# Earlier transposition of the first stick-breaking key pages, moved into the gaps between the feed-forward blocks and the mixer

A Trainium2 kernel in raw Bass, reviewed for correctness before it was run.

## The reference

~~~python
import jax, jax.numpy as jnp
from jax import lax
import numpy as np
D_MODEL = 1024
BATCH = 1
SEQ = 256
DEPTH = 2
DEC_BATCH = 8
DEC_SEQ = 8
PAST_LEN = 2048
PAGE_SIZE = 128
GLA_HEADS = 4
GLA_DK = 64
GLA_DV = 128
GLA_RANK = 16
GLA_TAU = 16.0
GLA_CHUNK = 64
SB_HEADS = 4
SB_DIM = 64
SB_BLOCK = 128
SB_BIAS_INIT = -8.0
CONV_CH = 256
CONV_WIDTH = 31
D_FF = 2816
EPS = 1e-6
GLA_QK = GLA_HEADS * GLA_DK
GLA_V = GLA_HEADS * GLA_DV
SB_W = SB_HEADS * SB_DIM
MIX_WIDTH = GLA_V + SB_W + CONV_CH
IN_SIZES = (GLA_QK, GLA_QK, GLA_V, GLA_V, GLA_RANK, SB_W, SB_W, SB_W, 2 * CONV_CH)
IN_COLS = sum(IN_SIZES)
kernel_name = "hymba_gla_stickbreak_conformer_macaron_step"
def rms_norm(x, g):
    xf = x.astype(jnp.float32)
    y = xf * lax.rsqrt(jnp.mean(xf * xf, axis=-1, keepdims=True) + EPS)
    return (y * g.astype(jnp.float32)).astype(x.dtype)
def layer_norm(x, g, b):
    xf = x.astype(jnp.float32)
    mu = jnp.mean(xf, axis=-1, keepdims=True)
    xc = xf - mu
    y = xc * lax.rsqrt(jnp.mean(xc * xc, axis=-1, keepdims=True) + EPS)
    return (y * g.astype(jnp.float32) + b.astype(jnp.float32)).astype(x.dtype)
def half_ffn(x, g_pre, g_post, w_gate, w_up, w_down):
    h = rms_norm(x, g_pre)
    f = (jax.nn.silu(h @ w_gate) * (h @ w_up)) @ w_down
    return x + 0.5 * rms_norm(f, g_post)
def gla_chunked(q, k, v, log_a, s0):
    B, T, H, dk = q.shape
    dv = v.shape[-1]
    C = min(GLA_CHUNK, T)
    n = -(-T // C)
    pad = n * C - T
    padt = lambda a: jnp.pad(a.astype(jnp.float32), ((0, 0), (0, pad), (0, 0), (0, 0)))
    to_chunks = lambda a: padt(a).reshape(B, n, C, H, a.shape[-1]).transpose(1, 0, 3, 2, 4)
    qs, ks, vs, as_ = to_chunks(q), to_chunks(k), to_chunks(v), to_chunks(log_a)
    tri = jnp.tril(jnp.ones((C, C), dtype=bool))
    def step(S, inp):
        qc, kc, vc, ac = inp
        b = jnp.cumsum(ac, axis=2)
        o_inter = jnp.einsum('bhtk,bhkv->bhtv', qc * jnp.exp(b), S)
        diff = b[:, :, :, None, :] - b[:, :, None, :, :]
        decay = jnp.exp(jnp.where(tri[:, :, None], diff, -jnp.inf))
        attn = jnp.einsum('bhtk,bhsk,bhtsk->bhts', qc, kc, decay)
        o = o_inter + jnp.einsum('bhts,bhsv->bhtv', attn, vc)
        b_last = b[:, :, -1:, :]
        S_new = jnp.exp(b_last[:, :, 0, :])[..., None] * S + jnp.einsum(
            'bhsk,bhsv->bhkv', kc * jnp.exp(b_last - b), vc)
        return S_new, o
    S, o = lax.scan(step, s0.astype(jnp.float32), (qs, ks, vs, as_))
    o = o.transpose(1, 0, 3, 2, 4).reshape(B, n * C, H, dv)[:, :T]
    return o, S
def stick_breaking(q, k, v, bias, q_pos, k_pos):
    B, Tq, H, d = q.shape
    qb = min(SB_BLOCK, Tq)
    nb = -(-Tq // qb)
    pad = nb * qb - Tq
    q = jnp.pad(q, ((0, 0), (0, pad), (0, 0), (0, 0)))
    q_pos = jnp.pad(q_pos, (0, pad), constant_values=-1)
    qs = q.reshape(B, nb, qb, H, d).transpose(1, 0, 2, 3, 4)
    ps = q_pos.reshape(nb, qb)
    scale = d ** -0.5
    kf = k.astype(jnp.float32)
    vf = v.astype(jnp.float32)
    bf = bias.astype(jnp.float32)[None, :, None, None]
    def block(args):
        qblk, pblk = args
        z = jnp.einsum('bqhd,bkhd->bhqk', qblk.astype(jnp.float32), kf) * scale + bf
        mask = (k_pos[None, :] < pblk[:, None])[None, None]
        log_1mb = jnp.where(mask, jax.nn.log_sigmoid(-z), 0.0)
        tail = lax.cumsum(log_1mb, axis=3, reverse=True) - log_1mb
        w = jnp.where(mask, jnp.exp(jax.nn.log_sigmoid(z) + tail), 0.0)
        return jnp.einsum('bhqk,bkhd->bqhd', w, vf)
    out = lax.map(block, (qs, ps))
    out = out.transpose(1, 0, 2, 3, 4).reshape(B, nb * qb, H, d)[:, :Tq]
    return out
def causal_dwconv(u, buf, w, b):
    C = u.shape[-1]
    full = jnp.concatenate([buf.astype(u.dtype), u], axis=1)
    y = lax.conv_general_dilated(full, w[:, None, :].astype(u.dtype), window_strides=(1,), padding='VALID',
                                 dimension_numbers=('NWC', 'WIO', 'NWC'), feature_group_count=C)
    return y + b, full[:, -(CONV_WIDTH - 1):]
def mixer(h, past_k, past_v, s0, buf, past_len, p):
    B, T, _ = h.shape
    z = h @ p['w_in']
    offs = np.cumsum(IN_SIZES)[:-1].tolist()
    gq, gk, gv, gg, glr, sq, sk, sv, cu = jnp.split(z, offs, axis=-1)
    q = gq.reshape(B, T, GLA_HEADS, GLA_DK) * (GLA_DK ** -0.5)
    k = gk.reshape(B, T, GLA_HEADS, GLA_DK)
    v = gv.reshape(B, T, GLA_HEADS, GLA_DV)
    log_a = (jax.nn.log_sigmoid((glr @ p['gla_w_a2'] + p['gla_b_a']).astype(jnp.float32)) / GLA_TAU)
    log_a = log_a.reshape(B, T, GLA_HEADS, GLA_DK)
    o_gla, s_new = gla_chunked(q, k, v, log_a, s0)
    o_gla = rms_norm(o_gla, p['gla_norm'].reshape(GLA_HEADS, GLA_DV)).reshape(B, T, GLA_V)
    o_gla = (o_gla * jax.nn.silu(gg.astype(jnp.float32))).astype(h.dtype)
    q_sb = sq.reshape(B, T, SB_HEADS, SB_DIM)
    k_new = sk.reshape(B, T, SB_HEADS, SB_DIM)
    v_new = sv.reshape(B, T, SB_HEADS, SB_DIM)
    k_all = jnp.concatenate([past_k.astype(k_new.dtype), k_new], axis=1)
    v_all = jnp.concatenate([past_v.astype(v_new.dtype), v_new], axis=1)
    q_pos = past_len + jnp.arange(T, dtype=jnp.int32)
    k_pos = jnp.arange(past_len + T, dtype=jnp.int32)
    o_sb = stick_breaking(q_sb, k_all, v_all, p['sb_bias'], q_pos, k_pos).reshape(B, T, SB_W).astype(h.dtype)
    a, gate = jnp.split(cu, 2, axis=-1)
    u = a * jax.nn.sigmoid(gate)
    y, buf_new = causal_dwconv(u, buf, p['conv_w'], p['conv_b'])
    y = jax.nn.silu(layer_norm(y, p['conv_norm_g'], p['conv_norm_b'])).astype(h.dtype)
    mix = jnp.concatenate([o_gla, o_sb, y], axis=-1)
    return mix @ p['w_out'], k_new, v_new, s_new, buf_new
def decoder_layer(x, past_k, past_v, s0, buf, past_len, p):
    x = half_ffn(x, p['ffn1_norm_pre'], p['ffn1_norm_post'], p['ffn1_w_gate'], p['ffn1_w_up'], p['ffn1_w_down'])
    m, k_new, v_new, s_new, buf_new = mixer(rms_norm(x, p['mix_norm_pre']), past_k, past_v, s0, buf, past_len, p)
    x = x + rms_norm(m, p['mix_norm_post'])
    x = half_ffn(x, p['ffn2_norm_pre'], p['ffn2_norm_post'], p['ffn2_w_gate'], p['ffn2_w_up'], p['ffn2_w_down'])
    return x, k_new, v_new, s_new, buf_new
def setup_inputs(seed: int = 0) -> dict:
    key = jax.random.key(seed)
    keys = jax.random.split(key, 32)
    f32 = jnp.float32
    nrm = lambda i, shape, scale: jax.random.normal(keys[i], shape, f32) * scale
    gain = lambda i, shape: 1.0 + 0.02 * jax.random.normal(keys[i], shape, f32)
    n_pages = PAST_LEN // PAGE_SIZE
    n_used = DEC_BATCH * n_pages
    n_pool = n_used + (n_used + 3) // 4
    page_table = jax.random.permutation(keys[4], n_pool)[:n_used].reshape(DEC_BATCH, n_pages).astype(jnp.int32)
    L, D, F = DEPTH, D_MODEL, D_FF
    return {
        'x_prompt': nrm(0, (BATCH, SEQ, D), 1.0),
        'x_sample': nrm(1, (DEC_BATCH, DEC_SEQ, D), 1.0),
        'cache_sb_k': nrm(2, (L, n_pool, PAGE_SIZE, SB_HEADS, SB_DIM), 1.0),
        'cache_sb_v': nrm(3, (L, n_pool, PAGE_SIZE, SB_HEADS, SB_DIM), 1.0),
        'page_table': page_table,
        'state_gla': nrm(5, (L, DEC_BATCH, GLA_HEADS, GLA_DK, GLA_DV), 1.0),
        'state_conv': nrm(6, (L, DEC_BATCH, CONV_WIDTH - 1, CONV_CH), 0.5),
        'ffn1_norm_pre': gain(7, (L, D)),
        'ffn1_norm_post': gain(8, (L, D)),
        'ffn1_w_gate': nrm(9, (L, D, F), D ** -0.5),
        'ffn1_w_up': nrm(10, (L, D, F), D ** -0.5),
        'ffn1_w_down': nrm(11, (L, F, D), F ** -0.5),
        'mix_norm_pre': gain(12, (L, D)),
        'mix_norm_post': gain(13, (L, D)),
        'w_in': nrm(14, (L, D, IN_COLS), D ** -0.5),
        'gla_w_a2': nrm(15, (L, GLA_RANK, GLA_QK), GLA_RANK ** -0.5),
        'gla_b_a': nrm(16, (L, GLA_QK), 0.1),
        'gla_norm': gain(17, (L, GLA_V)),
        'sb_bias': SB_BIAS_INIT + nrm(28, (L, SB_HEADS), 0.1),
        'conv_w': nrm(18, (L, CONV_WIDTH, CONV_CH), CONV_WIDTH ** -0.5),
        'conv_b': nrm(19, (L, CONV_CH), 0.02),
        'conv_norm_g': gain(20, (L, CONV_CH)),
        'conv_norm_b': nrm(21, (L, CONV_CH), 0.02),
        'w_out': nrm(22, (L, MIX_WIDTH, D), MIX_WIDTH ** -0.5),
        'ffn2_norm_pre': gain(23, (L, D)),
        'ffn2_norm_post': gain(24, (L, D)),
        'ffn2_w_gate': nrm(25, (L, D, F), D ** -0.5),
        'ffn2_w_up': nrm(26, (L, D, F), D ** -0.5),
        'ffn2_w_down': nrm(27, (L, F, D), F ** -0.5),
    }
def reference(x_prompt, x_sample, cache_sb_k, cache_sb_v, page_table, state_gla, state_conv,
              ffn1_norm_pre, ffn1_norm_post, ffn1_w_gate, ffn1_w_up, ffn1_w_down,
              mix_norm_pre, mix_norm_post, w_in, gla_w_a2, gla_b_a, gla_norm, sb_bias,
              conv_w, conv_b, conv_norm_g, conv_norm_b, w_out,
              ffn2_norm_pre, ffn2_norm_post, ffn2_w_gate, ffn2_w_up, ffn2_w_down):
    past_len = page_table.shape[1] * cache_sb_k.shape[2]
    B = x_prompt.shape[0]
    DB = x_sample.shape[0]
    xp, xs = x_prompt, x_sample
    pk, pv, ps, pc, sk, sv, ss, sc = [], [], [], [], [], [], [], []
    for l in range(DEPTH):
        p = dict(ffn1_norm_pre=ffn1_norm_pre[l], ffn1_norm_post=ffn1_norm_post[l], ffn1_w_gate=ffn1_w_gate[l],
                 ffn1_w_up=ffn1_w_up[l], ffn1_w_down=ffn1_w_down[l], mix_norm_pre=mix_norm_pre[l],
                 mix_norm_post=mix_norm_post[l], w_in=w_in[l], gla_w_a2=gla_w_a2[l], gla_b_a=gla_b_a[l],
                 gla_norm=gla_norm[l], sb_bias=sb_bias[l], conv_w=conv_w[l], conv_b=conv_b[l],
                 conv_norm_g=conv_norm_g[l], conv_norm_b=conv_norm_b[l], w_out=w_out[l],
                 ffn2_norm_pre=ffn2_norm_pre[l], ffn2_norm_post=ffn2_norm_post[l],
                 ffn2_w_gate=ffn2_w_gate[l], ffn2_w_up=ffn2_w_up[l], ffn2_w_down=ffn2_w_down[l])
        empty = jnp.zeros((B, 0, SB_HEADS, SB_DIM), xp.dtype)
        s0 = jnp.zeros((B, GLA_HEADS, GLA_DK, GLA_DV), jnp.float32)
        buf0 = jnp.zeros((B, CONV_WIDTH - 1, CONV_CH), xp.dtype)
        xp, k1, v1, s1, c1 = decoder_layer(xp, empty, empty, s0, buf0, 0, p)
        pk.append(k1); pv.append(v1); ps.append(s1); pc.append(c1)
        past_k = cache_sb_k[l][page_table].reshape(DB, past_len, SB_HEADS, SB_DIM)
        past_v = cache_sb_v[l][page_table].reshape(DB, past_len, SB_HEADS, SB_DIM)
        xs, k2, v2, s2, c2 = decoder_layer(xs, past_k, past_v, state_gla[l], state_conv[l], past_len, p)
        sk.append(k2); sv.append(v2); ss.append(s2); sc.append(c2)
    return (xp, xs, jnp.stack(pk), jnp.stack(pv), jnp.stack(ps), jnp.stack(pc),
            jnp.stack(sk), jnp.stack(sv), jnp.stack(ss), jnp.stack(sc))
_drawn_inputs = setup_inputs
def setup_inputs(seed=0):
    import zlib
    import numpy as np
    out = dict(_drawn_inputs(seed))
    spreads = {}
    factors = {'ffn1_norm_post': 2.881,
     'gla_norm': 14.361,
     'sb_bias': 8.0,
     'conv_norm_g': 16.857,
     'conv_norm_b': 16.859,
     'ffn2_norm_pre': 3.912,
     'ffn2_norm_post': 16.243,
     'mix_norm_post': 3.111}
    for name, (base, spread) in spreads.items():
        noise = np.random.default_rng([zlib.crc32(name.encode()), seed]).standard_normal(out[name].shape)
        drawn = base * np.exp(spread * noise) if base else spread * noise
        out[name] = __import__('jax').numpy.asarray(drawn.astype(out[name].dtype))
    for name, factor in factors.items():
        out[name] = (out[name] * factor).astype(out[name].dtype)
    return out
~~~

## The kernel before

This version passed the check below.

Parts that the change does not touch are left out, as marked.

~~~python
from contextlib import ExitStack
import numpy as np
import concourse.bass as bass
from concourse import mybir
ALU = mybir.AluOpType
ACT = mybir.ActivationFunctionType
F32 = mybir.dt.float32
F32R = mybir.dt.float32r
U8 = mybir.dt.uint8
I32 = mybir.dt.int32
P = 128
D = 1024
F = 2816
KD = D // P
FT = F // P
L = 2
TP = 256
DB, DT = 8, 8
TS = DB * DT
T = TP + TS
NT = 3
G = 4
PAGES = 16
H = 4
DK = 64
DV = 128
TAPS = 31
HALO = TAPS - 1
EXT = HALO + TP + DB * (HALO + DT)
EPS = 1e-6
NEG = -1e30
SLOTS = 8
LEAD = 6
DOWN = ((0, 8), (8, 7), (15, 7))
LEVELS = (1, 2, 4, 8, 16, 32, 64)
UNITS_IN = ([("sq", c, 1552 + P * c) for c in range(2)] + [("sk", c, 1808 + P * c) for c in range(2)]
# ... lines 37 to 40 left out
NIN = len(UNITS_IN)
U_FFN = 2 * FT + 3 * KD
U_IN = U_FFN
U_OUT = U_IN + NIN
U_FFN2 = U_OUT + KD
U_END = U_FFN2 + U_FFN
PAR = {}
# ... lines 48 to 53 left out
NPAR = _n
def constants():
# ... lines 56 to 73 left out
    put("gla_keep", np.tile(seg, (P, 1)))
# ... lines 75 to 88 left out
CONST, AT, LEVEL = constants()
SEMAPHORES = """
ident_loaded const_loaded pages_loaded x_loaded0 x_loaded1 x_stored x_turned x_placed par_loaded row_loaded state_loaded state_out conv_out
w_loaded0 w_loaded1 w_loaded2 w_loaded3 w_loaded4 w_loaded5 w_loaded6 w_loaded7 w_hi w_lo w_used act_step dve_step par_turned par_placed
par_ready sq_ready sx_done x_mean gate_r gt_ready r_ready h_hi h_lo v_turned v_placed x_ready gate_act gate_up gu_hi gu_lo f_ready
fsq_ready ss_done post_mean zin_act zin_dve glu_ready cleared cst_turned cst_placed rs_turned rs_placed sk_turned sk_placed
cso_turned cso_placed loga_pre loga_x loga_neg loga_l b_ready qk_d qk_e qk_ready qk_used att_done rect_done gates_ready khat_d khat_e khat_ready
# ... lines 96 to 98 left out
zn_prod zn_neg zn_l zn_lw wn_ready wn_turned wn_placed
kz_loaded ks_loaded0 ks_loaded1 kp_loaded0 kp_loaded1 vs_loaded0 vs_loaded1 vp_loaded0 vp_loaded1 kt_turned kt_copied kt_used
z_placed z_l lw_ready w_ready wt_turned wt_placed v_used po_prod oq_placed oq_turned so_done mix_hi mix_lo y_turned y_placed
"""
def per_layer():
    n = dict(state_loaded=64, state_out=112, conv_out=48, cst_turned=1, cst_placed=4, rs_turned=1, rs_placed=2, cleared=9, zin_act=6,
# ... lines 105 to 109 left out
             wn_ready=1, wn_turned=1, wn_placed=1, sk_turned=1, sk_placed=2, cso_turned=1, cso_placed=2, v_turned=6, v_placed=18,
             kz_loaded=256, ks_loaded0=448, ks_loaded1=448, kp_loaded0=448, kp_loaded1=448, vs_loaded0=512, vs_loaded1=512, vp_loaded0=512, vp_loaded1=512,
             kt_turned=64, kt_copied=64, kt_used=16, z_placed=ITS, z_l=ITS, lw_ready=ITS, w_ready=ITS, wt_turned=ITS,
             wt_placed=ITS, v_used=ITS, oq_placed=2, oq_turned=2, so_done=8, mix_hi=8, mix_lo=8)
    return n
# ... lines 115 to 124 left out
    for l in range(L):
        other = 4 * (l % 2)
        attn = 4 - other
        slot += [(u + other) % SLOTS for u in range(U_FFN)]
        slot += [attn + m if m < 4 else other + (m - 4) % 4 for m in range(NIN)]
        slot += [other + (n + 3) % 4 if n < 4 else attn + n - 4 for n in range(KD)]
        slot += [(u + other) % SLOTS for u in range(U_FFN)]
    return slot
SLOT = slots()
TURN = [SLOT[:u].count(SLOT[u]) for u in range(len(SLOT))]
BEFORE = [max((v for v in range(u) if SLOT[v] == SLOT[u]), default=None) for u in range(len(SLOT))]
TAPS_EARLY = {13: 1, 14: 1, 15: 1, 16: 1, 17: 1, 18: 1, 19: 1}
TAPS_LATE = {9: 2, 10: 2, 11: 2, 12: 1, 14: 2, 16: 2, 18: 2, 19: 1, 20: 3, 21: 2, 22: 2}
TURNS = {7: (0,), 8: (1,), 9: (2,), 10: (3, 4), 11: (5,), 12: (6, 7), 13: (8,), 14: (9,), 15: (10,), 16: (11,), 17: (12,), 18: (13,),
         19: (14,), 20: (15,), 21: (16,), 22: (17,)}
SLOT_OF = {h: m for m, hs in TURNS.items() for h in hs}
WEIGHTS_AT = {10: 0, 11: 1, 13: 2, 14: 3, 16: 4, 18: 5, 20: 6, 22: 7}
MEAN_BANK = (3, 5, 0, 1)
class Steps:
    def __init__(self, eng, own):
        self.eng, self.own, self.count, self.last = eng, own, {}, None
    def __call__(self, ins, sem=None):
        sem = self.own if sem is None else sem
        ins.then_inc(sem, 1)
        self.count[sem.name] = self.count.get(sem.name, 0) + 1
        self.last = (sem, self.count[sem.name])
        return ins
    def settle(self):
        self.eng.wait_ge(*self.last)
def tiles_of(u):
    v = u % U_END
    v = v - U_FFN2 if v >= U_FFN2 else v
    return DOWN[(v - 2 * FT) % 3][1] if 2 * FT <= v < U_FFN else KD
def build(nc, ins, outs):
# ... lines 159 to 265 left out
    bank = [stack.enter_context(nc.psum_tensor(f"bank{i}", [P, 512], F32)) for i in range(8)]
    sm = {name: stack.enter_context(nc.semaphore(name)) for name in SEMAPHORES.split()}
# ... lines 268 to 277 left out
    with nc.Block() as block:
        @block.sync
        def _(sp_):
# ... lines 281 to 304 left out
            for l in range(L):
                U = l * U_END
# ... lines 307 to 311 left out
                def keys(h):
                    if h % 2 == 0:
                        page_ids(sp_, ids, h // 2, (0, 1))
                    for b in (0, 1):
                        if h < 4:
                            sp_.wait_ge(sm["w_used"], U + U_IN + 4)
                        else:
                            sp_.wait_ge(*at("kt_turned", 4 * (h - 2) + b + 1))
                        for j in range(2):
                            sp_.dma_start(heads(kpg[l][:, h % 2, b, j, :]), page(sp_, ids[4 * b + 2 * (h % 2) + j], ins["cache_sb_k"], l)).then_inc(sm[f"ks_loaded{h % 2}"], 16)
                def values(it):
                    page_ids(sp_, ids, it, (0, 1))
                    for b in (0, 1):
                        if it == 0:
                            sp_.wait_ge(*at("kt_turned", 60))
                        elif it == 1:
                            sp_.wait_ge(*at("kt_used", 15))
# ... lines 329 to 363 left out
        def _(pool):
# ... lines 365 to 369 left out
            for l in range(L):
                U = l * U_END
                def at(name, n):
                    return sm[name], l * per[name] + n
                def keys(h):
                    if h % 2 == 0:
                        page_ids(pool, ids, h // 2, (2, 3))
                    for i, b in enumerate((2, 3)):
                        if h < 4:
                            pool.wait_ge(sm["w_used"], U + U_IN + 4)
                        else:
                            pool.wait_ge(*at("kt_turned", 4 * (h - 2) + b + 1))
                        for j in range(2):
                            pool.dma_start(heads(kpg[l][:, h % 2, b, j, :]), page(pool, ids[4 * i + 2 * (h % 2) + j], ins["cache_sb_k"], l)).then_inc(sm[f"kp_loaded{h % 2}"], 16)
                def values(it):
                    page_ids(pool, ids, it, (2, 3))
                    for i, b in enumerate((2, 3)):
                        if it == 0:
                            pool.wait_ge(*at("kt_turned", 64))
                        elif it == 1:
                            pool.wait_ge(*at("kt_used", 16))
# ... lines 391 to 398 left out
                for h in range(2):
                    for b in range(G):
                        for j in range(2):
                            pool.dma_start(heads(kpz[:, h, b, j, :]), page(pool, ids[4 * b + 2 * h + j], ins["cache_sb_k"], l)).then_inc(sm["kz_loaded"], 16)
                pool.wait_ge(sm["w_used"], U + U_IN)
                for p_ in range(2):
# ... lines 405 to 410 left out
                pool.wait_ge(*at("cleared", 2))
                pool.memset(qb[:, :, :], 0.0).then_inc(sm["cleared"], 1)
                pool.wait_ge(*at("cleared", 3))
                pool.memset(att[:, :, :, :], 0.0).then_inc(sm["cleared"], 1)
# ... lines 415 to 450 left out
        def _(pe):
            pe.wait_ge(sm["ident_loaded"], 16)
            for j in range(KD):
# ... lines 454 to 457 left out
                for n in range(NT):
                    rows = P if n < 2 else TS
                    ins_ = pe.transpose(bank[j % 4][:, n * P:n * P + rows], xn[0:rows, n, j * P:(j + 1) * P],
                                        cst_("ident", rows, rows))
                ins_.then_inc(sm["x_turned"], 1)
                if j == 3:
                    pe.wait_ge(sm["par_loaded"], 16 * len(PAR))
                    for l in range(L):
                        ins_ = pe.transpose(bank[4][:, l * P:l * P + NPAR], parn[:, l, :], cst_("ident", NPAR, NPAR))
                    ins_.then_inc(sm["par_turned"], 1)
            def unit(u, out, rhs_h, rhs_l, k0=0, tiles=KD, part=None):
# ... lines 469 to 475 left out
                if k == n - 1:
                    last.then_inc(sm["w_used"], 1)
            def entry(u0, M, banks):
                for k in range(KD):
                    pe.wait_ge(sm["h_hi"], 8 * M + k + 1)
                    for q, b_ in enumerate(banks):
                        slot = SLOT[u0 + q]
                        if k == 0:
                            pe.wait_ge(sm["w_lo"], u0 + q + 1)
                        pe.matmul(b_[:, 0:T], w_h[:, slot, k, :], hh[:, k, :], start=(k == 0), stop=False)
                        pe.matmul(b_[:, 0:T], w_l[:, slot, k, :], hh[:, k, :], start=False, stop=False)
                    pe.wait_ge(sm["h_lo"], 8 * M + k + 1)
                    for q, b_ in enumerate(banks):
                        last = pe.matmul(b_[:, 0:T], w_h[:, SLOT[u0 + q], k, :], hl[:, k, :], start=False, stop=(k == KD - 1))
                        if k == KD - 1:
                            last.then_inc(sm["w_used"], 1)
            def x_mean(M, b_):
                pe.wait_ge(sm["sx_done"], M + 1)
                pe.matmul(b_[:, 0:T], cst_("mean_d"), sx[:, :], start=True, stop=True).then_inc(sm["x_mean"], 1)
            def post_mean(N):
                pe.wait_ge(sm["ss_done"], 6 * N + 6)
                pe.matmul(bank[0][:, 0:T], cst_("mean_d"), ss[:, :], start=True, stop=False)
                pe.wait_ge(sm["fsq_ready"], 8 * N + 8)
                pe.matmul(bank[0][:, 0:T], cst_("mean_d"), sq[:, 1, :], start=False, stop=True).then_inc(sm["post_mean"], 1)
            def ffn(k2, M, U0):
                g0 = FT * k2
                entry(U0, M, [ffn_bank(0, n) for n in range(4)])
                for i in range(1, FT // 2):
                    for t in range(2):
                        if i >= 2:
                            pe.wait_ge(sm["gate_r"], g0 + 2 * (i - 2) + t + 1)
                        unit(U0 + 4 * i + 2 * t, ffn_bank(i, 2 * t)[:, 0:T], hh, hl)
                        if i == 1 and t == 0:
                            if M == 0:
                                pe.wait_ge(sm["const_loaded"], 16)
                            x_mean(M, bank[3])
                        if i >= 2:
                            pe.wait_ge(sm["gate_up"], g0 + 2 * (i - 2) + t + 1)
                        elif t:
                            pe.wait_ge(sm["r_ready"], 2 * M + 1)
                        unit(U0 + 4 * i + 2 * t + 1, ffn_bank(i, 2 * t + 1)[:, 0:T], hh, hl)
                Ud = U0 + 2 * FT
                for n in range(KD):
                    if n < 4:
                        pe.wait_ge(sm["gate_up"], g0 + FT - 2)
                    else:
                        pe.wait_ge(sm["f_ready"], 8 * M + n - 3)
                    for m, (k0, kn_) in enumerate(DOWN):
                        if n == 0:
                            pe.wait_ge(sm["gu_lo"], g0 + k0 + kn_)
                        unit(Ud + 3 * n + m, bank[n % 4][:, 0:T], guh, gul, k0, FT)
                post_mean(M)
            for l in range(L):
                U = l * U_END
                M1 = 3 * l + 1
                sbb, wa2 = sbb_all[:, l, :], wa2_all[:, l, :]
                def at(name, n):
                    return sm[name], l * per[name] + n
                ffn(2 * l, 3 * l, U)
                def turn_state():
                    pe.wait_ge(*at("state_loaded", 64))
                    pe.wait_ge(sm["r_ready"], 2 * M1 + 1)
                    for n in range(NT):
                        rows = P if n < 2 else TS
                        last = pe.matmul(bank[7][0:rows, 480 + n:481 + n], rs[0:1, n * P:n * P + rows], cst_("ident", 1, 1), start=True, stop=True)
                    last.then_inc(sm["rs_turned"], 1)
                    for g in range(2):
                        for c in range(2):
                            last = pe.transpose(bank[7][:, (2 * g + c) * 120:(2 * g + c) * 120 + 120],
                                                cst[0:120, g, c * P:(c + 1) * P], cst_("ident", 120, 120))
                    last.then_inc(sm["cst_turned"], 1)
                def turn_values(k_):
                    pe.wait_ge(*at("zin_act", k_ + 1))
                    if k_:
                        pe.wait_ge(*at("v_placed", 3 * k_))
                    else:
                        pe.wait_ge(*at("zn_neg", 1))
                    for n in range(NT):
                        rows = P if n < 2 else TS
                        last = pe.transpose(bank[5][0:rows, n * P:(n + 1) * P], fT[:, 4 + k_ % 2, n * P:n * P + rows], cst_("ident"))
                    last.then_inc(sm["v_turned"], 1)
                def level_free(n_):
# ... lines 558 to 568 left out
                def level_prompt(n_):
# ... lines 570 to 573 left out
                    for n in range(2):
                        for h in range(H):
                            r, p_ = head(h)
                            if n_ < 6:
                                c = slice(n * P, (n + 1) * P)
                                last = pe.matmul(bank[6 + h % 2][:, (2 * n + p_) * P:(2 * n + p_ + 1) * P], k_[r, p_, c], q_[r, p_, c], start=True, stop=True)
                                continue
                            for c0 in range(0, P, 2 * w):
                                s0 = n * P + c0
                                last = pe.matmul(bank[6 + h % 2][c0:c0 + w, (2 * n + p_) * w:(2 * n + p_ + 1) * w],
                                                 k_[r, p_, s0:s0 + w], q_[r, p_, s0 + w:s0 + 2 * w], start=True, stop=True)
                    last.then_inc(sm["qk_used"], 1)
                def level_sample(n_):
                    pe.wait_ge(*at("att_done", level_copies(n_) - 2))
                    q_ = gq if n_ == 0 else qt[:, n_ % 2]
                    k_ = gk if n_ == 0 else kt[:, n_ % 2]
                    for h in range(H):
                        r, p_ = head(h)
                        last = pe.matmul(bank[6 + h % 2][0:TS, p_ * TS:(p_ + 1) * TS], k_[r, p_, TP:T], q_[r, p_, TP:T], start=True, stop=True)
                    last.then_inc(sm["qk_used"], 1)
                def turn_keys(h, batches):
                    for b in batches:
                        if h < 2:
                            src = kpz[:, h]
                            pe.wait_ge(*at("kz_loaded", 256))
                        else:
                            src = kpg[l][:, h % 2]
                            pe.wait_ge(*at(f"ks_loaded{h % 2}" if b < 2 else f"kp_loaded{h % 2}", 64 * (h // 2)))
                        if h == 0 and b < 2:
                            pe.wait_ge(*at("zin_dve", 4))
                        else:
                            pe.wait_ge(*at("kt_copied", 4 * h + b - 1))
                        for p_ in range(2):
                            for j in range(2):
                                last = pe.transpose(bank[2 + b % 2][:, p_ * 256 + j * P:p_ * 256 + (j + 1) * P], src[:, b, j, p_ * P:(p_ + 1) * P], cst_("ident"))
                        last.then_inc(sm["kt_turned"], 1)
                def scores(h):
                    it = h // 2
                    pe.wait_ge(*at("kt_copied", 4 * h + 4))
                    if h == 0:
                        pe.wait_ge(*at("zin_dve", 5))
                    if h % 2 == 0 and it:
                        pe.wait_ge(*at("z_placed", it))
                    for p_ in range(2):
                        for b in range(G):
                            c0 = (it // (PAGES // 4) * G + b) * 32
                            last = pe.matmul(bank[4][32 * b:32 * b + 32, h % 2 * 256:(h % 2 + 1) * 256],
                                             qb[:, p_, c0:c0 + 32], kT[l][:, h % 2, b, p_, :],
                                             start=(p_ == 0), stop=(p_ == 1), skip_group_check=True)
                    last.then_inc(sm["kt_used"], 1)
                def new_scores():
                    pe.wait_ge(*at("qb_ready", 4))
                    pe.wait_ge(*at("zin_dve", 6))
                    for g in range(DB // G):
                        for p_ in range(2):
                            for b in range(G):
                                c0 = (G * g + b) * 32
                                last = pe.matmul(bank[5][32 * b:32 * b + 32, g * TS:(g + 1) * TS], qb[:, p_, c0:c0 + 32],
                                                 ks[:, p_, TP:T], start=(p_ == 0), stop=(p_ == 1), skip_group_check=True)
                    last.then_inc(sm["zn_prod"], 1)
                def new_weights():
                    pe.wait_ge(*at("wn_ready", 1))
                    for g in range(DB // G):
                        last = pe.transpose(bank[6][0:TS, g * P:(g + 1) * P], zn[:, g, :], cst_("ident"))
                    last.then_inc(sm["wn_turned"], 1)
                def log_gates():
# ... lines 640 to 646 left out
                def turn_rows():
                    pe.wait_ge(*at("loga_x", 2))
                    for n in range(NT):
                        rows = P if n < 2 else TS
                        for c in range(2):
                            last = pe.transpose((bank[7] if n < 2 else bank[6])[0:rows, (n % 2) * 256 + c * P + 256 * (n == 2):(n % 2) * 256 + (c + 1) * P + 256 * (n == 2)],
                                                ks[:, c, n * P:n * P + rows], cst_("ident"))
                    last.then_inc(sm["sk_turned"], 1)
                def turn_conv():
                    pe.wait_ge(*at("sk_placed", 2))
                    pe.wait_ge(*at("wn_placed", 1))
                    for c in range(2):
                        pe.wait_ge(*at("conv_packed", c + 1))
                        for g in range(2):
                            pe.transpose(bank[7][0:120, (2 * g + c) * P:(2 * g + c + 1) * P], cst[:, c, g * 120:g * 120 + 120], cst_("ident"))
                        last = pe.transpose(bank[6][0:HALO, c * P:(c + 1) * P], ext[:, c, TP:TP + HALO], cst_("ident"))
                    last.then_inc(sm["cso_turned"], 1)
                def turn_khat():
# ... lines 665 to 667 left out
                    for n in range(NT):
                        rows = P if n < 2 else TS
                        for p_ in range(2):
                            last = pe.transpose((bank[6] if n < 2 else bank[4])[0:rows, (n % 2) * 256 + p_ * P:(n % 2) * 256 + (p_ + 1) * P],
                                                kt[:, 0, p_, n * P:n * P + rows], cst_("ident"))
                    last.then_inc(sm["knat_turned"], 1)
                def turn_weights(it):
                    pe.wait_ge(*at("w_ready", it + 1))
                    if it == 4:
                        pe.wait_ge(*at("o_r", 2))
                    elif it:
                        pe.wait_ge(*at("wt_placed", it))
                    else:
                        pe.wait_ge(*at("v_placed", 18))
                    for j in range(4):
                        last = pe.transpose(bank[5][:, j * P:(j + 1) * P], z_[:, it, j * P:(j + 1) * P], cst_("ident"))
                    last.then_inc(sm["wt_turned"], 1)
                def new_values(g):
# ... lines 686 to 688 left out
                        pe.wait_ge(*at("rect_done", 6))
                    pe.matmul(bank[7][:, 0:256], wTn[:, g, :], svn[:, 2, :], start=True, stop=False, skip_group_check=True)
                def values(it):
                    pe.wait_ge(*at("wt_placed", it + 1))
                    pe.wait_ge(*at(f"vs_loaded{it % 2}", 128 * (it // 2 + 1)))
                    pe.wait_ge(*at(f"vp_loaded{it % 2}", 128 * (it // 2 + 1)))
                    for j in range(4):
                        for b in range(G):
                            last = pe.matmul(bank[7][32 * b:32 * b + 32, 0:256], wT[:, it, j, 32 * b:32 * b + 32],
                                             vpg[l][it % 2][:, b, j, :], start=False, stop=(j == 3 and it % 4 == 3), skip_group_check=True)
                    last.then_inc(sm["v_used"], 1)
                entry(U + U_IN, M1, [in_bank(m) for m in range(4)])
                for m in range(4, NIN):
                    u, out = U + U_IN + m, in_bank(m)[:, 0:T]
                    if m < 7:
                        unit(u, out, hh, hl)
                        if m == 4:
                            x_mean(M1, bank[7])
                        if m == 6:
                            turn_state()
                        continue
                    h, last_h = TURNS[m][0], TURNS[m][-1]
                    if h < 2 * ITS:
                        turn_keys(h, (0, 1))
                    if 0 < h <= 2 * ITS:
                        scores(h - 1)
                    if m == 8:
                        new_scores()
                    if 14 <= m < 18:
                        level_sample(m - 14)
                    if m == 22:
# ... lines 720 to 790 left out
                def pz_products(h):
                    r, p_ = head(h)
                    pe.matmul(bank[h % 2][:, p_ * P:(p_ + 1) * P], ks[r, p_, P:TP], qs[r, p_, P:TP], start=True, stop=True)
                    return pe.matmul(bank[2 + h % 2][:, p_ * TP:(p_ + 1) * TP], ks[r, p_, 0:P], qs[r, p_, 0:TP], start=True, stop=True)
                pe.wait_ge(*at("kt_copied", 64))
                pe.wait_ge(*zin_done(at, NIN - 2))
                pz_products(0)
# ... lines 798 to 832 left out
                for h in range(H):
                    r, p_ = head(h)
                    c0 = p_ * TP
                    pe.matmul(bank[3][r, c0:c0 + TP], svn[:, 0, h * DK:(h + 1) * DK],
                              ps_z[:, 1 + p_, (h % 2) * TP:(h % 2 + 1) * TP], start=True, stop=False, skip_group_check=True)
                    last = pe.matmul(bank[3][r, c0 + P:c0 + TP], svn[:, 1, h * DK:(h + 1) * DK],
                                     ps_z[:, 0, h * P:(h + 1) * P], start=False, stop=True, skip_group_check=True)
                last.then_inc(sm["po_prod"], 1)
# ... lines 841 to 849 left out
                for b in range(DB):
# ... lines 851 to 854 left out
                    for h in range(H):
                        r, p_ = head(h)
                        c0 = (b % 2) * 256 + p_ * DV
                        last = pe.matmul(bank[S_BANK[b // 2]][r, c0:c0 + DV], knm[:, b, h * DK:(h + 1) * DK],
                                         gv[0:TS, 2, h * DV:(h + 1) * DV], start=True, stop=True)
                    if b % 2:
# ... lines 861 to 870 left out
                pe.wait_ge(*at("conv_r", 1))
                turn_weights(6)
                values(6)
                out_part(2, 4)
                turn_weights(7)
                values(7)
                out_part(4, 5)
                outputs(1)
                out_part(5, 8)
                for n in range(4, KD):
                    if n == 4:
                        pe.wait_ge(*at("so_done", 8))
                    unit(U + U_OUT + n, bank[n][:, 0:T], hh, hl)
                post_mean(M1)
                ffn(2 * l + 1, 3 * l + 2, U + U_FFN2)
            for g in range(2):
                pe.wait_ge(sm["x_ready"], 8 * (3 * L - 1) + 4 * g + 4)
                for n in range(NT):
                    rows = P if n < 2 else TS
                    for j in range(4):
                        last = pe.transpose(bank[2 + 2 * n + g][0:rows, j * P:(j + 1) * P], xT[:, 4 * g + j, n * P:n * P + rows], cst_("ident"))
                    last.then_inc(sm["y_turned"], 1)
        @block.scalar
        def _(act):
            A = Steps(act, sm["act_step"])
            nsa = nc.scalar.activation
            for name, at_ in PAR.items():
                src = ins[name].rearrange("l k (r c) -> (k r) l c", c=P) if name == "conv_w" else ins[name].rearrange("l (r c) -> r l c", c=P)
                act.dma_start(parn[at_:at_ + src.shape[0], :, :], src).then_inc(sm["par_loaded"], 16)
            def hi(u):
                if u >= L * U_END:
                    return
                slot, n = SLOT[u], tiles_of(u)
                act.wait_ge(w_loaded[slot], 16 * (TURN[u] + 1))
                A(nsa(w_h[:, slot, 0:n, :], raw[:, slot, 0:n, :], ACT.Copy), sm["w_hi"])
            def rsqrt(mean, out, tmp, done):
                A(nsa(tmp, mean, ACT.Ln, bias=cst_("eps")))
                A.settle()
                return A(nsa(out, tmp, ACT.Exp, scale=-0.5), done)
            def exp_ln():
                act.preload_act_table_set("natural_log_exp_and_others")
            def evac_f(N, n, u, b_):
                act.wait_ge(sm["w_used"], u + 1)
                if n >= 3:
                    act.wait_ge(sm["ss_done"], 6 * N + n - 2)
                A(nsa(sq[:, n % 2, :] if n else ss[:, :], b_[:, 0:T], ACT.Square), sm["fsq_ready"])
                A(nsa(fT[:, n, :], b_[:, 0:T], ACT.Copy), sm["f_ready"])
            def post_norm(N):
                act.wait_ge(sm["post_mean"], N + 1)
                rsqrt(bank[0][:, 0:T], rs[:, :], rln[:, :], sm["r_ready"])
            def entry(M, u0, b_):
                for j in range(KD):
                    if M:
                        act.wait_ge(sm["x_ready"], 8 * (M - 1) + j + 1)
                    else:
                        if j == 0:
                            act.wait_ge(sm["par_ready"], 1)
                        act.wait_ge(sm["x_placed"], j + 1)
                    A(nsa(hh[:, j, :], xT[:, j, :], ACT.Copy, scale=par_all[:, M // 3, 8 * (M % 3) + j:8 * (M % 3) + j + 1]), sm["h_hi"])
                    A(nsa(fT[:, j, :], xT[:, j, :], ACT.Square), sm["sq_ready"])
                    if M == 0 and j == 3:
                        hi(0)
                        hi(1)
                for q in range((2, 5, 4)[M % 3] if M != 3 else 5, 8):
                    hi(u0 + q)
                act.wait_ge(sm["x_mean"], M + 1)
                rsqrt(b_[:, 0:T], rs[:, :], rln[:, :], sm["r_ready"])
            def ffn(k2, M, U0):
                g0 = FT * k2
                entry(M, U0, bank[3])
                if k2 % 2:
                    act.wait_ge(sm["state_out"], (k2 + 1) // 2 * per["state_out"])
                    act.wait_ge(sm["conv_out"], (k2 + 1) // 2 * per["conv_out"])
                for i in range(FT // 2):
                    for t in range(2):
                        act.wait_ge(sm["gate_r"], g0 + 2 * i + t + 1)
                        if i:
                            act.wait_ge(sm["gate_up"], g0 + 2 * i + t - 1)
                        A(nsa(sg[:, t, :], gr[:, t, :], ACT.Silu), sm["gate_act"])
# ... lines 950 to 952 left out
                        act.wait_ge(sm["gt_ready"], g0 + 2 * i + t + 1)
                        A(nsa(guh[:, 2 * i + t, :], gt[:, t, :], ACT.Copy), sm["gu_hi"])
                Ud = U0 + 2 * FT
                exp_ln()
# ... lines 957 to 963 left out
            for l in range(L):
                U = l * U_END
# ... lines 966 to 972 left out
                def place_state():
                    act.wait_ge(*at("cst_turned", 1))
                    act.wait_ge(*at("cleared", 2))
                    for g in range(2):
                        for c in range(2):
                            dst = ext[:, c, HALO + TP:].rearrange("p (b t) -> p b t", b=DB)[:, 4 * g:4 * g + 4, 0:HALO]
                            A(nsa(dst, bank[7][:, (2 * g + c) * 120:(2 * g + c + 1) * 120].rearrange("p (b t) -> p b t", b=4), ACT.Copy), sm["cst_placed"])
                    A(nsa(rsT[:, 0:2], bank[7][:, 480:482], ACT.Copy), sm["rs_placed"])
                    A(nsa(rsT[0:TS, 2:3], bank[7][0:TS, 482:483], ACT.Copy), sm["rs_placed"])
                def place_queries():
                    act.wait_ge(*at("cleared", 3))
                    act.wait_ge(*at("zin_dve", 2))
                    for h2 in range(2):
                        r = slice(h2 * DK, (h2 + 1) * DK)
                        for p_ in range(2):
                            dst = qb[r, p_, :].rearrange("p (b h q) -> p b h q", h=H, q=DT)[:, :, 2 * p_ + h2, :]
                            A(nsa(dst, qs[r, p_, TP:T].rearrange("p (b q) -> p b q", q=DT), ACT.Copy), sm["qb_ready"])
                def place_values(k_):
                    dst, c0 = (svn, k_ * P) if k_ < 2 else (gv, (k_ - 2) * P)
                    act.wait_ge(*at("v_turned", k_ + 1))
                    if k_ == 0:
                        act.wait_ge(*at("cleared", 9))
                    for n in range(NT):
                        rows = P if n < 2 else TS
                        A(nsa(dst[0:rows, n, c0:c0 + P], bank[5][0:rows, n * P:(n + 1) * P], ACT.Copy, scale=rsT[0:rows, n:n + 1]), sm["v_placed"])
                def decays(n_):
                    act.wait_ge(*at("qk_d", n_))
                    d = dd[:, n_ % 2, :, 0:T if n_ <= 3 else TP]
                    A(nsa(d, d, ACT.Abs))
                    A.settle()
                    A(nsa(d, d, ACT.Exp, scale=-1.0 / 16), sm["qk_e"])
                def place_rects(n_):
                    w = LEVELS[n_ - 1]
                    act.wait_ge(*at("qk_used", level_parts(n_)))
                    for h2 in range(2):
                        for c0 in range(0, P, 2 * w):
                            A(nsa(att[c0:c0 + w, 0:2, h2::2, c0 + w:c0 + 2 * w].rearrange("p n h t -> p (n h) t"),
                                  bank[6 + h2][c0:c0 + w, 0:4 * w].rearrange("p (a t) -> p a t", a=4), ACT.Copy), sm["rect_done"])
                def copy_keys(h, batches):
                    for b in batches:
                        act.wait_ge(*at("kt_turned", 4 * h + b + 1))
                        if h >= 2:
                            act.wait_ge(*at("kt_used", h - 1))
                        A(nsa(kT[l][:, h % 2, b].rearrange("p a c -> p (a c)"), bank[2 + b % 2][:, :], ACT.Copy), sm["kt_copied"])
                def place_scores(it):
                    act.wait_ge(*at("kt_used", 2 * it + 2))
                    if it == 0:
                        act.wait_ge(*at("bq_ready", 1))
                    else:
                        act.wait_ge(*at("lw_ready", it))
                    A(nsa(z_[:, it, :], bank[4][:, :], ACT.Identity, bias=bq[:, :]))
                    A(nsa(t_[:, :], bank[4][:, :], ACT.Abs, bias=bq[:, :]), sm["z_placed"])
                def softplus(it):
                    A.settle()
                    A(nsa(t_[:, :], t_[:, :], ACT.Exp, scale=-1.0))
# ... lines 1028 to 1032 left out
                def place_weights(it):
                    act.wait_ge(*at("wt_turned", it + 1))
                    A(nsa(wT[:, it].rearrange("p n c -> p (n c)"), bank[5][:, :], ACT.Copy), sm["wt_placed"])
                place_state()
                hi(U + U_IN + 8)
                for m in range(7, NIN):
                    what = UNITS_IN[m][0]
                    for h in TURNS[m]:
                        if h < 2 * ITS:
                            copy_keys(h, (0, 1))
                        if m == 7:
                            place_queries()
                        if h >= 2 and h % 2 == 0:
                            place_scores(h // 2 - 1)
                        if h == TURNS[m][0]:
# ... lines 1048 to 1184 left out
        def _(dve):
            V = Steps(dve, sm["dve_step"])
# ... lines 1187 to 1216 left out
            def post_norm(N):
                dve.wait_ge(sm["r_ready"], 2 * N + 2)
                more = N + 1 < 3 * L
                def term(j):
# ... lines 1221 to 1223 left out
                def add(j, done):
                    dve.wait_ge(*done)
                    V(dve.tensor_tensor(xT[:, j, :], xT[:, j, :], ht[:, j % 2, :], ALU.add), sm["x_ready"])
                dve.wait_ge(sm["f_ready"], 8 * N + 8)
                add(0, term(0))
                add(1, term(1))
# ... lines 1230 to 1238 left out
            def settle_in(M, u0):
                sum_squares(M)
                for q in range(4 if M % 3 == 2 else 5, 8):
                    lo(u0 + q)
                dve.wait_ge(sm["r_ready"], 2 * M + 1)
            def ffn(k2, M, U0):
                g0 = FT * k2
                settle_in(M, U0)
                if k2 % 2:
                    dve.wait_ge(sm["state_out"], (k2 + 1) // 2 * per["state_out"])
                    dve.wait_ge(sm["conv_out"], (k2 + 1) // 2 * per["conv_out"])
                for i in range(FT // 2):
                    for t in range(2):
# ... lines 1252 to 1286 left out
            for l in range(L):
                U = l * U_END
# ... lines 1289 to 1535 left out
MIX_ORDER = (0, 1, 2, 3, 6, 7, 4, 5)
O_BANK = (6, 4)
S_BANK = (2, 3, 0, 1)
def head(h):
    return slice((h % 2) * DK, (h % 2 + 1) * DK), h // 2
ITS = DB // G * (PAGES // 4)
def first_page(it):
    return PAGES - 4 - it % (PAGES // 4) * 4
_INS = ["x_prompt", "x_sample", "cache_sb_k", "cache_sb_v", "page_table", "state_gla", "state_conv", "ffn1_norm_pre",
# ... lines 1545 to 1547 left out
_OUTS = [("y_prompt", (1, TP, D)), ("y_sample", (DB, DT, D)), ("prompt_sb_k", (L, 1, TP, H, DK)),
# ... lines 1549 to 1552 left out
def kernel(**inputs):
# ... lines 1554 to 1558 left out
    ins = {name[3:]: nc.dram_tensor(name, a.shape, mybir.dt.from_np(a.dtype), kind="ExternalInput").ap()
           for name, a in arrays.items()}
    outs = {name: nc.dram_tensor(f"out_{name}", shape, F32, kind="ExternalOutput").ap() for name, shape in _OUTS}
# ... lines 1562 to 1565 left out
~~~

## The change

The tensor engine is idle after each feed-forward block while the post-norm and the next entry norm run. This version uses that gap to transpose the first page pair of layer 0 and the first two page pairs of layer 1. Banks that are already drained hold the results, and the scalar engine copies them back in place into `kpz` between steps of its entry loop. `scores` then reads those pairs from `kpz` instead of `kT`, and the mixer loop skips the turns and copies already done.

~~~diff
--- before.py
+++ after.py
@@ -136,8 +136,9 @@
 TAPS_EARLY = {13: 1, 14: 1, 15: 1, 16: 1, 17: 1, 18: 1, 19: 1}
 TAPS_LATE = {9: 2, 10: 2, 11: 2, 12: 1, 14: 2, 16: 2, 18: 2, 19: 1, 20: 3, 21: 2, 22: 2}
 TURNS = {7: (0,), 8: (1,), 9: (2,), 10: (3, 4), 11: (5,), 12: (6, 7), 13: (8,), 14: (9,), 15: (10,), 16: (11,), 17: (12,), 18: (13,),
          19: (14,), 20: (15,), 21: (16,), 22: (17,)}
+KEYS_EARLY = ((0,), (0, 1))
 SLOT_OF = {h: m for m, hs in TURNS.items() for h in hs}
 WEIGHTS_AT = {10: 0, 11: 1, 13: 2, 14: 3, 16: 4, 18: 5, 20: 6, 22: 7}
 MEAN_BANK = (3, 5, 0, 1)
 class Steps:
@@ -503,8 +504,10 @@
                 for i in range(1, FT // 2):
                     for t in range(2):
                         if i >= 2:
                             pe.wait_ge(sm["gate_r"], g0 + 2 * (i - 2) + t + 1)
+                        elif k2 == 2 and t == 0:
+                            keys_early_copied(1, 0)
                         unit(U0 + 4 * i + 2 * t, ffn_bank(i, 2 * t)[:, 0:T], hh, hl)
                         if i == 1 and t == 0:
                             if M == 0:
                                 pe.wait_ge(sm["const_loaded"], 16)
@@ -524,15 +527,29 @@
                         if n == 0:
                             pe.wait_ge(sm["gu_lo"], g0 + k0 + kn_)
                         unit(Ud + 3 * n + m, bank[n % 4][:, 0:T], guh, gul, k0, FT)
                 post_mean(M)
+            def turn_keys_early(l2, h, banks, N):
+                pe.wait_ge(sm["kz_loaded"], 256 * (l2 + 1))
+                for b, b_ in enumerate(banks):
+                    if b_ == 0:
+                        pe.wait_ge(sm["r_ready"], 2 * N + 2)
+                    elif b_ < 4:
+                        pe.wait_ge(sm["f_ready"], 8 * N + 5 + b_)
+                    for p_ in range(2):
+                        for j in range(2):
+                            last = pe.transpose(bank[b_][:, p_ * 256 + j * P:p_ * 256 + (j + 1) * P], kpz[:, h, b, j, p_ * P:(p_ + 1) * P], cst_("ident"))
+                    last.then_inc(sm["kt_turned"], 1)
+            def keys_early_copied(l2, h):
+                pe.wait_ge(sm["kt_copied"], 64 * l2 + 4 * h + 4)
             for l in range(L):
                 U = l * U_END
                 M1 = 3 * l + 1
                 sbb, wa2 = sbb_all[:, l, :], wa2_all[:, l, :]
                 def at(name, n):
                     return sm[name], l * per[name] + n
                 ffn(2 * l, 3 * l, U)
+                turn_keys_early(l, l, (4, 5, 6, 7), 3 * l)
                 def turn_state():
                     pe.wait_ge(*at("state_loaded", 64))
                     pe.wait_ge(sm["r_ready"], 2 * M1 + 1)
                     for n in range(NT):
@@ -591,16 +608,18 @@
                         r, p_ = head(h)
                         last = pe.matmul(bank[6 + h % 2][0:TS, p_ * TS:(p_ + 1) * TS], k_[r, p_, TP:T], q_[r, p_, TP:T], start=True, stop=True)
                     last.then_inc(sm["qk_used"], 1)
                 def turn_keys(h, batches):
+                    if h in KEYS_EARLY[l]:
+                        return
                     for b in batches:
                         if h < 2:
                             src = kpz[:, h]
                             pe.wait_ge(*at("kz_loaded", 256))
                         else:
                             src = kpg[l][:, h % 2]
                             pe.wait_ge(*at(f"ks_loaded{h % 2}" if b < 2 else f"kp_loaded{h % 2}", 64 * (h // 2)))
-                        if h == 0 and b < 2:
+                        if h == len(KEYS_EARLY[l]) and b < 2:
                             pe.wait_ge(*at("zin_dve", 4))
                         else:
                             pe.wait_ge(*at("kt_copied", 4 * h + b - 1))
                         for p_ in range(2):
@@ -617,9 +636,9 @@
                     for p_ in range(2):
                         for b in range(G):
                             c0 = (it // (PAGES // 4) * G + b) * 32
                             last = pe.matmul(bank[4][32 * b:32 * b + 32, h % 2 * 256:(h % 2 + 1) * 256],
-                                             qb[:, p_, c0:c0 + 32], kT[l][:, h % 2, b, p_, :],
+                                             qb[:, p_, c0:c0 + 32], kpz[:, h, b, p_, :] if h in KEYS_EARLY[l] else kT[l][:, h % 2, b, p_, :],
                                              start=(p_ == 0), stop=(p_ == 1), skip_group_check=True)
                     last.then_inc(sm["kt_used"], 1)
                 def new_scores():
                     pe.wait_ge(*at("qb_ready", 4))
@@ -700,8 +719,10 @@
                 entry(U + U_IN, M1, [in_bank(m) for m in range(4)])
                 for m in range(4, NIN):
                     u, out = U + U_IN + m, in_bank(m)[:, 0:T]
                     if m < 7:
+                        if m == 4:
+                            keys_early_copied(l, l)
                         unit(u, out, hh, hl)
                         if m == 4:
                             x_mean(M1, bank[7])
                         if m == 6:
@@ -882,8 +903,10 @@
                         pe.wait_ge(*at("so_done", 8))
                     unit(U + U_OUT + n, bank[n][:, 0:T], hh, hl)
                 post_mean(M1)
                 ffn(2 * l + 1, 3 * l + 2, U + U_FFN2)
+                if l == 0:
+                    turn_keys_early(1, 0, (1, 2, 3, 0), 2)
             for g in range(2):
                 pe.wait_ge(sm["x_ready"], 8 * (3 * L - 1) + 4 * g + 4)
                 for n in range(NT):
                     rows = P if n < 2 else TS
@@ -918,8 +941,9 @@
             def post_norm(N):
                 act.wait_ge(sm["post_mean"], N + 1)
                 rsqrt(bank[0][:, 0:T], rs[:, :], rln[:, :], sm["r_ready"])
             def entry(M, u0, b_):
+                l2, h, banks = {1: (0, 0, (4, 5, 6, 7)), 3: (1, 0, (1, 2, 3, 0)), 4: (1, 1, (4, 5, 6, 7))}.get(M, (0, 0, ()))
                 for j in range(KD):
                     if M:
                         act.wait_ge(sm["x_ready"], 8 * (M - 1) + j + 1)
                     else:
@@ -930,8 +954,12 @@
                     A(nsa(fT[:, j, :], xT[:, j, :], ACT.Square), sm["sq_ready"])
                     if M == 0 and j == 3:
                         hi(0)
                         hi(1)
+                    if banks and 3 <= j < 7:
+                        b = j - 3
+                        act.wait_ge(sm["kt_turned"], 64 * l2 + 4 * h + b + 1)
+                        A(nsa(kpz[:, h, b].rearrange("p a c -> p (a c)"), bank[banks[b]][:, :], ACT.Copy), sm["kt_copied"])
                 for q in range((2, 5, 4)[M % 3] if M != 3 else 5, 8):
                     hi(u0 + q)
                 act.wait_ge(sm["x_mean"], M + 1)
                 rsqrt(b_[:, 0:T], rs[:, :], rln[:, :], sm["r_ready"])
@@ -1008,8 +1036,10 @@
                         for c0 in range(0, P, 2 * w):
                             A(nsa(att[c0:c0 + w, 0:2, h2::2, c0 + w:c0 + 2 * w].rearrange("p n h t -> p (n h) t"),
                                   bank[6 + h2][c0:c0 + w, 0:4 * w].rearrange("p (a t) -> p a t", a=4), ACT.Copy), sm["rect_done"])
                 def copy_keys(h, batches):
+                    if h in KEYS_EARLY[l]:
+                        return
                     for b in batches:
                         act.wait_ge(*at("kt_turned", 4 * h + b + 1))
                         if h >= 2:
                             act.wait_ge(*at("kt_used", h - 1))
~~~

## The check

The check is the build for the chip, then a run in the instruction-level simulator with its race detector on. The run must end, and the outputs must be finite and agree with the reference within bounds. The ways it can end:

A. it passes
B. a data race: two accesses to the same memory (SBUF, PSUM or DRAM) that nothing orders, a PSUM bank conflict among them
C. a semaphore race: a wait that different increments can meet, or an increment or clear that is not ordered with a wait and can change what the wait sees
D. deadlock or hang: instructions wait on each other for ever, whether the build finds the cycle, the simulator stops, or the run times out
E. NaN or inf turns up in an output or on the way
F. wrong values: finite, but they differ from the reference by more than the check allows
G. a read of memory that was never written or still holds another tile's data, or an access out of bounds
H. the build refuses the kernel: no space, an operand or instruction that the hardware rules do not allow, or a check of the builder such as low-precision accumulation
I. the chip stops the program with an error

## The review, before the run

**Counts.** `kt_turned` and `kt_copied` stay at 64 per layer.
- Layer 0: the early turn of h=0 gives 1..4, and `turn_keys(1)` continues at 5.
- Layer 1: h=0 gives 65..68 after layer 0's second FFN. h=1 gives 69..72 after the first FFN, and h=2 starts at 73.
- The scalar engine's waits `64 * l2 + 4 * h + b + 1` and the PE's `64 * l2 + 4 * h + 4` match these values.
- `kt_used` still rises 16 times per layer.

**Early banks 4 to 7.** Their last FFN use is i=10. The PE waits for `gu_lo` at g0+22 before the last down product of n=0, so the vector engine has drained them. The mixer reuses them from m=4, behind `keys_early_copied(l, l)`, which asks for 4 or 72. Safe, assuming the hidden `in_bank` puts units 0..3 in banks 0..3.

**Early banks 1, 2, 3, 0.** `f_ready` at `8 * N + 5 + b_` is the copy of n = 4 + b_, which sits in that bank. Bank 0 waits for `r_ready` at 2N+2, the read of the post mean. The next FFN writes banks 0..3 only from i=1, behind kt_copied 68. Safe.

**kpz in place.** The scalar copy waits for the `kt_turned` value of the block it overwrites. The PE waited for `kz_loaded` before transposing, so load, transpose and copy are chained. Pool reloads `kpz` for layer 1 only after its layer-0 `values(0)`, which waits for kt_turned 64. That comes after `scores(0)` in PE order. Safe unless hidden code aliases `kpz`.

**Deadlock.** The PE issues the early turns before it waits for the next `h_hi`. The scalar engine's `r_ready` for the post norm precedes its entry loop. The `kz_loaded` DMAs precede Pool's wait on `w_used`. No cycle is visible.

**Layout.** The flat copy gives [p_, 256] per batch, the same as `kT`. Pointing `scores` at `kpz` keeps shape and values.

**Turn banks 2 and 3.** The first regular turn is now h == `len(KEYS_EARLY[l])` and takes the `zin_dve` 4 wait. Later turns use `4 * h + b - 1`, which still names the previous copy out of the same bank.

**Least trusted: `qb` in `scores(0)`.** The scalar engine writes `qb` in `place_queries`, which runs at m=7 between `copy_keys(0, (0, 1))` and the later copies of batches 2 and 3.

`scores` has no wait on `qb_ready`. Before the change, its `pe.wait_ge(*at("kt_copied", 4 * h + 4))` at h=0 asked for copy 4. The scalar engine issues that copy after `place_queries`, so the wait covered the query writes as well.

Now copies 1..4 of layer 0 (65..68 of layer 1) happen in the scalar `entry`, long before `place_state` and `place_queries`. The wait is already met and says nothing about `qb`.

The remaining waits ahead of `scores(0)` at m=8 do not help:
- `turn_keys(1)` waits for `kz_loaded` and `zin_dve` 4 in layer 0, and returns at once in layer 1.
- `scores(0)` waits for `zin_dve` 5, a vector-engine event that signals a drained bank 4.
- `new_scores` does wait for `qb_ready` 4, but the loop calls it after `scores(h - 1)`.
- Unit 7 needs weights whose `hi` is issued in `entry`. Even unit 8's `hi` is issued before the m=7 loop starts.

The PE therefore reads `qb[:, p_, c0:c0 + 32]` with nothing visible ordering it after the scalar writes. Nothing visible orders it after Pool's `qb` memset either, since that order also ran through `place_queries`. Both layers have the hole. `scores(1)` is covered because it follows `new_scores`. Even if timing happens to give the right numbers, a race detector sees an unordered write and read. Only a wait in the left-out loop lines could close this.

**Numerics.** Unchanged if ordered.

Chances: A 9%, B 82%, C 1%, D 3%, E 1%, F 2%, G 1%, H 1%, I 0%.
Forecast: B

## The result

The version failed with a data race.

~~~text
RaceCondition: Single-core race (core 0)
READ(qb_78) without proper synchronization with prior op WRITE(qb_78) which is Pool instruction #31, but this READ is only synchronized with Pool instructions through #4.
Prior Instruction I-3011 :  PL Memset wait:S[cleared]>=2 out=[dt.float32@qb_78_set:[[512, 128], [1, 512]]] mode=Const constant=0  update:S[cleared]++1
Current Instruction I-7316 :  PE Matmult wait:S[zin_dve]>=5 out=[dt.float32@bank4_set:[[512, 32], [1, 256]]] in=[dt.float32@kpz_103_set:[[4096, 128], [1, 256]], dt.float32@qb_78_set:[[512, 128], [1, 32]]] start_tensor_calc=True stop_tensor_calc=False tile_size=(128, 32) tile_position=(0, 0) 
~~~

## The repair

A later version passed the same check. Against the failing version:

~~~diff
--- before.py
+++ after.py
@@ -625,18 +625,19 @@
                         for p_ in range(2):
                             for j in range(2):
                                 last = pe.transpose(bank[2 + b % 2][:, p_ * 256 + j * P:p_ * 256 + (j + 1) * P], src[:, b, j, p_ * P:(p_ + 1) * P], cst_("ident"))
                         last.then_inc(sm["kt_turned"], 1)
                 def scores(h):
                     it = h // 2
                     pe.wait_ge(*at("kt_copied", 4 * h + 4))
                     if h == 0:
                         pe.wait_ge(*at("zin_dve", 5))
+                        pe.wait_ge(*at("qb_ready", 4))
                     if h % 2 == 0 and it:
                         pe.wait_ge(*at("z_placed", it))
                     for p_ in range(2):
                         for b in range(G):
                             c0 = (it // (PAGES // 4) * G + b) * 32
                             last = pe.matmul(bank[4][32 * b:32 * b + 32, h % 2 * 256:(h % 2 + 1) * 256],
                                              qb[:, p_, c0:c0 + 32], kpz[:, h, b, p_, :] if h in KEYS_EARLY[l] else kT[l][:, h % 2, b, p_, :],
                                              start=(p_ == 0), stop=(p_ == 1), skip_group_check=True)
                     last.then_inc(sm["kt_used"], 1)
~~~

## Why

**What the wait used to cover.** `scores(0)` reads `qb[:, p_, c0:c0 + 32]`. `qb` has two writers in each layer. Pool clears it with `pool.memset(qb[:, :, :], 0.0)`, which raises `cleared`. The scalar engine then fills it in `place_queries`, which first does `act.wait_ge(*at("cleared", 3))` and raises `qb_ready` four times (two values of `h2` by two of `p_`).

`scores` never waited for `qb_ready`. Before the change it got its order from `pe.wait_ge(*at("kt_copied", 4 * h + 4))`. At h=0 this asks for the fourth key copy of the layer. The scalar engine calls `copy_keys(0, (0, 1))` and `place_queries()` at m=7, and the copies of batches 2 and 3 came later, in lines left out. So copy 4 stood behind the query writes, and those stood behind the memset. One wait carried both, and that version passed.

**How the change broke the chain.** The scalar `entry` now makes the copies of page pair h=0, for j = 3..6, with `A(nsa(kpz[:, h, b]...), sm["kt_copied"])`. `copy_keys(0, ...)` returns at once. In layer 0, `kt_copied` is 4 before `place_state` and `place_queries` run. The PE has already asked for 4 at `keys_early_copied(l, l)`, at m=4. In `scores(0)` the same value proves nothing about `qb`.

`scores(0)` is called at m=8, where `TURNS[8]` is `(1,)`, and before `new_scores`, which holds the only visible PE wait on `qb_ready`. The one other wait in `scores(0)` is `zin_dve` 5.

**The message.** The matmul waits for `S[zin_dve]>=5` and reads `kpz` and `qb` into bank 4 at `tile_position=(0, 0)` with `start_tensor_calc=True`. That is p_=0, b=0 of `scores(0)`. The value 5 has no layer offset, so this is layer 0. The memset waits for `S[cleared]>=2`, also layer 0. It is Pool instruction #31, while the PE is ordered after Pool only through #4.

**The repair.** It adds one line, `pe.wait_ge(*at("qb_ready", 4))`, under `if h == 0:`. Four increments mean that all of `place_queries` is done, and `place_queries` waits for `cleared` 3. The PE is therefore ordered after the scalar writes and after the memset.

This cures the fault: the missing dependency is now stated, and nothing is hidden from the detector. It adds no cycle: the waits in `place_queries` are `cleared` 3 and `zin_dve` 2, the PE asked for `qb_ready` 4 right after `scores(0)` in any case, and the later version passed. Through `at` it serves both layers. Later calls of `scores` follow on the same engine. The wait inside `new_scores` is now repeated but harmless. The early turns, the in-place copies and the `kpz` operand are unchanged by the repair. Their own accesses were not at fault; the early copies matter because they meet `kt_copied` 4 before `qb` is written.

**Not settled.** The tool stopped at one pair. It does not show that the scalar writes of `qb`, or the same read in layer 1, would also have been reported. By the printed code both had the same hole. Whether the numbers would have come out wrong was not run.

## On a chip

The fault is real on a chip too: the Trainium skill's big-picture architecture page says that engines run in parallel, synchronise only through semaphores, and that unsynchronised access to the same memory is a real hazard. If the PE got there first, it would multiply by a `qb` that is old, cleared or half filled and give wrong scores with nothing to signal it. Whether the timing would ever let that happen is not shown.

## The review in hindsight

The forecast was right, with the right buffer and the right call. The deciding step was to ask what the unchanged wait `pe.wait_ge(*at("kt_copied", 4 * h + 4))` had been proving besides the copy: "The wait is already met and says nothing about `qb`" is the review's finding. It then went through the remaining waits ahead of `scores(0)` at m=8 and saw that `new_scores`, which does wait for `qb_ready`, comes after it.

The review put the scalar writes first and the memset second, and the tool named the memset. Both hang on the same lost chain, and the review said so. Its other findings (counts, banks, `kpz` in place, no deadlock) agree with the pass of the repaired version, which kept all those lines.

## What to carry to other kernels

When a producer step moves earlier, look at every wait on its semaphore and list what else that engine did before the old increment. Each of those writes may have been ordered by that wait alone. Here the counts stayed correct, but the value 4 (68 in layer 1) no longer stood behind the writes of `qb`. Give each buffer an operation reads its own wait, as `new_scores` did with `qb_ready`, when the shared one no longer stands behind its writer.
